# A change to a kernel

A Trainium2 kernel in raw Bass. Each change is traced through the code before it is run; then its result is given, and at the end why.

## The inputs

From the reference program:

~~~python
D_MODEL = 1024
BATCH = 1
SEQ = 512
DEPTH = 2
N_MIXERS = 2
EXPAND = 2
D_INNER = EXPAND * D_MODEL
CONV_WIDTH = 31
CONV_IN_PROJ = 3 * D_INNER
RET_HEADS = 4
RET_QK_DIM = D_MODEL // RET_HEADS
RET_V_DIM = D_INNER // RET_HEADS
RET_IN_PROJ = 2 * RET_HEADS * RET_QK_DIM + 2 * D_INNER
CHUNK = 128
ROPE_BASE = 10000.0
EPS = 1e-6
N_CONV_LAYERS = (DEPTH + 1) // 2
N_RET_LAYERS = DEPTH // 2
_first_inputs = first_inputs
_narrow_inputs = first_inputs
CTX_LEN = 256
GRID_W = 64
HEAD_DIM = 64
N_HEADS = 8
N_KV_HEADS = 2
GQA = N_HEADS // N_KV_HEADS
ATTN_WIDTH = N_HEADS * HEAD_DIM
KV_WIDTH = N_KV_HEADS * HEAD_DIM
WINDOW = 128
ATTN_BLOCK = 128
ATTN_SCALE = HEAD_DIM ** -0.5
CONV_WIDTH_2 = D_MODEL // 4
GM_WIDTH = D_MODEL // 4
GM_GROUPS = 4
GM_HEAD = GM_WIDTH // GM_GROUPS
MIX_WIDTH = ATTN_WIDTH + CONV_WIDTH_2 + GM_WIDTH
IN_WIDTH = ATTN_WIDTH + 2 * KV_WIDTH + 3 * CONV_WIDTH_2 + 2 * GM_WIDTH
N_GROUPS = 4
EXP_PER_GROUP = 8
TOP_K = 2
D_EXPERT = D_MODEL // 2
def setup_inputs(seed=0):
    out = dict(first_inputs(seed))
    for name, value in second_inputs(seed + 1).items():
        if name != "x":
            out[name + "_2"] = value
    return out
def setup_inputs(seed=0):
    import zlib
    import numpy as np
    out = dict(_drawn_inputs(seed))
    spreads = {}
    factors = {'attn_sink_2': 8.0, 'gm_bs_2': 8.0, 'b_rg_2': 5.139, 'b_re_2': 5.978}
    for name, (base, spread) in spreads.items():
        noise = np.random.default_rng([zlib.crc32(name.encode()), seed]).standard_normal(out[name].shape)
        drawn = base * np.exp(spread * noise) if base else spread * noise
        out[name] = __import__('jax').numpy.asarray(drawn.astype(out[name].dtype))
    for name, factor in factors.items():
        out[name] = (out[name] * factor).astype(out[name].dtype)
    return out
~~~

## The kernel

This version passes the check below. Parts that the changes do not touch are left out, as marked.

~~~python
from contextlib import ExitStack
import concourse.bass as bass
import numpy as np
from concourse import mybir
ALU = mybir.AluOpType
ACT = mybir.ActivationFunctionType
AX = mybir.AxisListType
F32 = mybir.dt.float32
I32 = mybir.dt.int32
P = 128
D = 1024
KD = D // P
S = 512
C = 256
TX, TC = S // P, C // P
T = TX + TC
DI = 2 * D
KI = DI // P
TAPS = 31
RH, RQK, RV = 4, 256, 512
# ... lines 21 to 29 left out
CW = 512
CHUNK = KD * CW
BIG = 1e30
LAYERS = 2
# ... lines 34 to 36 left out
XRES = 6 * CHUNK
TAB = XRES + T * D
TAB_N = 1600
SMALL = TAB + TAB_N
SMALL_N = 1024
# ... lines 42 to 44 left out
T_ID, T_TRI, T_BAND, T_ROPE, T_FREQ = 0, 128, 256, 1152, 1408
T_EI, T_BI, T_TOK, T_OFF = 1409, 1441, 1489, 1495
# ... lines 47 to 52 stand in the diff
    t[:, T_ID:T_ID + P] = np.eye(P)
    t[:, T_TRI:T_TRI + P] = i[:, None] < i[None, :]
# ... lines 55 to 60 left out
    tok = np.arange(S)
# ... lines 62 to 74 left out
    for l, n in enumerate((S + C, S)):
        t[:, T_OFF + E * l:T_OFF + E * (l + 1)] = (e % 2) * (E // 2 + 2 * n // SB + 1)
# ... lines 77 to 83 stand in the diff
        psum = ctx.enter_context(nc.psum_tensor("psum", [P, 8 * 512], F32))
        made = {}
        def sem(name):
            if name not in made:
                made[name] = ctx.enter_context(nc.semaphore(name))
            return made[name]
        def mem(at, n, parts=P):
            return arena[0:parts, at:at + n]
        def mem3(at, n, m, parts=P):
            return arena[0:parts, at:at + n * m].rearrange("p (n m) -> p n m", n=n)
        def bank(b, n=512, at=0):
            return psum[:, b * 512 + at:b * 512 + at + n]
        def bcast(ap, parts=P):
            return ap.partition_broadcast(parts)
        ident = mem(TAB + T_ID, P)
        tri = mem(TAB + T_TRI, P)
        xr = mem3(XRES, T, D)
        small = mem(SMALL, SMALL_N)
        stats = mem(SMALL + V_ST, SMALL_N - V_ST)
        mod = nc.dram_tensor("mod_rows", (2, LAYERS * 6 * D), F32, kind="Internal").ap()
# ... lines 104 to 122 left out
        def ada_rows(g, who):
            rows = arena[who:97 + who:32, W0 + 18944 + 384 * (g % 2):W0 + 18944 + 384 * (g % 2) + 384]
# ... lines 125 to 138 left out
        r_s = [mem(FREE2 + o, S - P * j) for j, o in enumerate((0, 512, 896, 1152))]
# ... lines 140 to 145 stand in the diff
        b_gmT = mem3(FREE2 + 3072, 2, T * P)
# ... lines 147 to 149 left out
        b_mod = [mem(W0 + D * j, D) for j in range(6)]
        b_ln = [mem(W0 + 6144 + D * j, D) for j in range(2)]
# ... lines 152 to 164 left out
        b_tmp = mem(W0 + 8192, D)
# ... lines 166 to 198 left out
        def full(l):
            return list(range(T)) if l == 0 else list(range(TX))
        NBS = [E // 2 + 2 * len(full(l)) * P // SB for l in range(LAYERS)]
        NR = [2 * (n + 1) for n in NBS]
        moe_in = [nc.dram_tensor(f"moe_in{l}", (len(full(l)) * P, D), F32, kind="Internal").ap() for l in range(LAYERS)]
# ... lines 204 to 218 left out
        RANGE = [(0, S, 1), (S, C, S + 3)]
# ... lines 220 to 230 left out
        def chain(eng, name):
            n = [0]
            s = sem(name)
            def link(ins):
                n[0] += 1
                ins.then_inc(s, 1)
                eng.wait_ge(s, n[0])
            return link
        o0, C0 = in_outputs(0), chunks_before(0, T)
        TOTAL = {
# ... lines 241 to 246 left out
            "meta": 1, "wr": 32, "ws": 16, "hx2_out": 16 * T,
# ... lines 248 to 258 stand in the diff
            return 2 * (i_ % (4 if q % 2 == 0 else 2))
        ADA_OUT = 128
        REUSED = [
            {"w1": ("cv_w0", 192), "w3": ("cv_w1", 192), "w2": ("const_in", 32), "gather": ("tok0", 64),
# ... lines 263 to 278 left out
        def rounds(eng, l, last, step, first=2):
# ... lines 280 to 308 left out
        S_B2 = []
# ... lines 310 to 327 left out
        def _(sp):
# ... lines 329 to 354 left out
            def load(n):
# ... lines 356 to 358 left out
                elif n >= 3:
                    name, count = stream_done[n - 3]
                    sp.wait_ge(sem(name), count)
                sp.dma_start(slot(n).rearrange("p (k c) -> p k c", k=stream[n].shape[1]), stream[n])\
# ... lines 363 to 368 stand in the diff
                    sp.wait_ge(sem("y_ready"), KI)
                    sp.dma_start(r_pos.bitcast(I32), bcast(a["positions"][0])).then_inc(sem("pos_in"), 16)
                    sp.dma_start(mem(W0 + 16384, RH * S), a["decay"]).then_inc(sem("pos_in"), 16)
# ... lines 372 to 374 left out
            for l in range(LAYERS):
                sp.dma_start(mem(SMALL + V_SINK + AH * l, AH), bcast(a["attn_sink"][l])).then_inc(sem("rows_in"), 16)
                sp.dma_start(mem(SMALL + V_RB + (NG + E) * l, NG + E), bcast(a["b_router"][l]))\
                    .then_inc(sem("rows_in"), 16)
            sp.wait_ge(sem("ri_dve"), 16)
            for t in range(TC):
# ... lines 381 to 405 stand in the diff
                for n in range(base if l == 0 else base + 3, base + 6):
                    load(n)
                sp.wait_ge(sem("at_o"), past("at_o", l) + 4 * nt)
                for who in ((0, 1) if l == 0 else (0,)):
# ... lines 410 to 414 left out
                kk = (KD, KD, KE)
# ... lines 416 to 426 stand in the diff
                    sp.dma_start(m_w[1][j], ws[j][:, kk[j]:2 * kk[j], :]).then_inc(moe(l, 1, what), 16)
# ... lines 428 to 432 left out
                def expert(s, i):
                    at = i + s * (NBS[l] + 1)
                    return (sp.value_load(g_be[0:1, bass.ds(at, 1)], min_val=0, max_val=E - 1),
                            sp.value_load(g_new[0:1, bass.ds(at, 1)], min_val=0, max_val=1))
                def load_step(s, i, early):
# ... lines 438 to 441 left out
                    if early >= 1:
                        e, new = expert(s, i)
# ... lines 444 to 449 stand in the diff
                        sp.sem_inc(sem("settled"), 1)
                sp.wait_ge(sem("m_done"), l + 1)
                for t in full(l):
# ... lines 453 to 464 stand in the diff
        def _(act):
            link = chain(act, "act_chain")
            def sum_squares(r, junk, ready):
# ... lines 468 to 470 left out
                act.activation(stats[:, 4:5], stats[:, 0:1], ACT.Copy).then_inc(sem("rms_ss"), 1)
            def root(r):
                act.wait_ge(sem("rms_ms"), past("rms_ms", r) + 1)
                act.activation(stats[:, 8:12], stats[:, 0:4], ACT.Sqrt).then_inc(sem("rms_sd"), 1)
# ... lines 475 to 480 left out
            sum_squares(0, mem(FREE2, D), lambda t: act.wait_ge(sem("x_in"), 16 * TX) if t == 0 else None)
# ... lines 482 to 495 left out
            act.activation(c_mean, bank(6), ACT.Copy).then_inc(sem("ln_act"), 1)
            act.sem_inc(sem("ln_sqadd"), 2)
# ... lines 498 to 505 left out
            with act.Fori(0, KI // 2) as i:
                for p in range(2):
                    act.wait_ge(sem("ln_n"), 2 * i + (p + 1))
                    act.wait_ge(sem("y_ready_tok"), 2 * i + (p + 1))
                    act.activation(c_tmp2[p], c_tmp[p], ACT.Silu,
                                   bias=small[:, bass.ds(i * 2 + (V_LNB + p), 1)],
                                   scale=small[:, bass.ds(i * 2 + (V_LNG + p), 1)]).then_inc(sem("ln_s"), 1)
# ... lines 513 to 518 stand in the diff
            for n in range(4, 12):
# ... lines 520 to 528 left out
            for h in range(RH):
                for t in range(TX):
                    act.wait_ge(sem("ra_o"), TX * h + t + 1)
                    link(act.activation(r_junk, bank(4 + t), ACT.Square, accum_out=stats[:, 16 + t:17 + t]))
                act.activation(stats[:, 28:29], stats[:, 16:17], ACT.Copy).then_inc(sem("ra_ss"), 1)
                act.wait_ge(sem("ra_ms"), h + 1)
# ... lines 535 to 548 stand in the diff
                    .then_inc(sem("row_sd"), 1)
# ... lines 550 to 557 stand in the diff
                        continue
# ... lines 559 to 563 left out
                    t0, tn, place = RANGE[part]
                    dst = b_cv[:, f, t0:t0 + tn] if kind == "cb" else b_u[:, f, place:place + tn]
                    act.activation(dst, bank(n % 8, tn), ACT.Copy).then_inc(sem("in_act"), 1)
                for i_, t in enumerate(tiles):
                    act.wait_ge(sem("qt"), past("qt", l) + i_ + 1)
                    act.activation(b_qT[:, :, t * P:(t + 1) * P], bank(6).rearrange("p (j n) -> p j n", j=4),
                                   ACT.Copy).then_inc(sem("qT"), 1)
                act.wait_ge(sem("gm_ve"), past("gm_ve", l) + 1)
                act.activation(stats[:, 190:190 + nt], stats[:, 184:184 + nt], ACT.Sqrt).then_inc(sem("gm_sd"), 1)
                act.wait_ge(sem("gm_t"), past("gm_t", l) + 1)
                for f in range(2):
                    act.activation(b_gmT[:, f, 0:S], bank(2 + f), ACT.Copy).then_inc(sem("gmT"), 1)
                    if l == 0:
                        act.activation(b_gmT[:, f, S:S + C], bank(4 + f, C), ACT.Copy).then_inc(sem("gmT"), 1)
# ... lines 578 to 594 left out
                def attended(i):
                    n = queries[i]
                    act.wait_ge(sem("at_pv"), past("at_pv", l) + chunks_before(l, i + 1))
                    for kv in range(KVH):
                        o = bank(6 + i % 2)[HD * kv:HD * kv + HD].rearrange("p (j a n) -> p j a n", a=2, n=P)
                        for h_ in range(2):
                            act.activation(b_att[HD * h_:HD * h_ + HD, 2 * kv:2 * kv + 2, n * P:(n + 1) * P],
                                           o[:, :, h_, :], ACT.Copy).then_inc(sem("at_o"), 1)
# ... lines 603 to 618 left out
                            sink_exp(i + 1)
# ... lines 620 to 628 stand in the diff
                act.activation(ge, ge, ACT.Exp).then_inc(sem("rt_act"), 1)
# ... lines 630 to 634 left out
                def first_half(s, i, early):
# ... lines 636 to 638 left out
                    act.activation(m_y[s][:, 0:CW], bank(4 * s + 3)[0:SB], ACT.Copy).then_inc(moe(l, s, "y"), 1)
# ... lines 640 to 647 left out
                for s in range(2):
# ... lines 649 to 659 stand in the diff
                    for t in range(TX):
                        m = pe.transpose(bank(6 + k % 2, P, t * P), xn[:, t, k * P:(k + 1) * P], ident)
                    m.then_inc(sem("rms_tp"), 1)
            transposes(0, c_xn)
            pe.wait_ge(sem("rms_hT"), past("rms_hT", 0) + KD)
# ... lines 665 to 715 left out
            pe.wait_ge(sem("rms_hT"), past("rms_hT", 1) + KD)
# ... lines 717 to 723 stand in the diff
                for j in range(4):
                    for k in range(KD):
# ... lines 726 to 730 left out
            def r_scores(h):
                for j in range(TX):
                    n = TX * h + j
                    if n >= 2:
                        pe.wait_ge(sem("ra_s"), n - 1)
# ... lines 736 to 740 left out
            def r_values(h):
                for i in range(TX):
                    pe.wait_ge(sem("ra_s"), TX * h + i + 1)
# ... lines 744 to 762 left out
            for h in range(1, RH):
                r_scores(h)
                r_turn(h - 1)
                r_values(h)
# ... lines 767 to 782 stand in the diff
                nt, base = len(tiles), S_B2[l]
                for i_ in range(T):
                    mod_transposes(2 * l, i_)
                pe.wait_ge(sem("hx_Ta"), past("hx_Ta", 2 * l) + T)
                pe.wait_ge(sem("hx_Td"), past("hx_Td", 2 * l) + T)
# ... lines 788 to 840 left out
                def scores(i, pair):
                    n = queries[i]
                    keys, first = att_keys(n), att_split(n)
# ... lines 844 to 910 left out
                        pe.wait_ge(sem("hx_Ta"), past("hx_Ta", 2 * l + 1) + i_)
                        pe.wait_ge(sem("hx_Td"), past("hx_Td", 2 * l + 1) + i_)
# ... lines 913 to 917 left out
                pe.wait_ge(sem("tok0"), past("tok0", l) + 16)
# ... lines 919 to 987 left out
        def _(dve):
# ... lines 989 to 1009 left out
            PER = TAPS + 2
            with dve.Fori(0, 4) as i:
                for s, p in ((0, 0), (0, 1), (1, 0), (1, 1)):
                    q = 2 * s + p
                    base = (4 * PER) * i + q * PER
# ... lines 1015 to 1024 left out
                    for j in range(TAPS):
# ... lines 1026 to 1028 left out
                        if j == 0:
                            ins = dve.tensor_scalar(acc, u, w[:, 0:1], w[:, TAPS:TAPS + 1], ALU.mult, ALU.add)
                        elif j == 1:
                            ins = dve.tensor_scalar(acc, u, w[:, 1:2], None, ALU.mult)
                        else:
                            ins = dve.scalar_tensor_tensor(out=acc, in0=u, scalar=w[:, j:j + 1], in1=acc,
# ... lines 1035 to 1063 left out
                        dve.tensor_tensor(xh, xh, bank(2 * t + hf), ALU.add).then_inc(sem("op_x"), 1)
            residual(0)
            dve.wait_ge(sem("op_x"), past("op_x", 0) + 8)
# ... lines 1067 to 1083 left out
            dve.sem_inc(sem("rot_arg"), 1)
            dve.wait_ge(sem("rot"), 2)
            for n in range(4):
                for j in range(2):
# ... lines 1088 to 1094 left out
                    link(dve.tensor_tensor(o1, o1, r_t[0], ALU.subtract))
                    link(dve.tensor_tensor(o2, b1, r_sin, ALU.mult))
# ... lines 1097 to 1102 stand in the diff
                    n = TX * h + j
                    dve.wait_ge(sem("ra_sc"), n + 1)
                    if h >= 1 and j == 0:
                        dve.wait_ge(sem("ra_o"), TX * h)
                    dve.tensor_tensor(r_s[j], bank(j % 2, S - P * j), r_decay[:, h, 0:S - P * j], ALU.mult)\
                        .then_inc(sem("ra_s"), 1)
# ... lines 1109 to 1127 left out
            for h in range(1, RH):
                r_decayed(h)
                r_gate(h - 1)
                r_norm(h)
# ... lines 1132 to 1145 stand in the diff
                    for hf in range(2):
                        link(dve.bn_stats(stats[:, 100 + 12 * i_ + 6 * hf:106 + 12 * i_ + 6 * hf],
                                          xr[:, tiles[i_], hf * CW:(hf + 1) * CW]))
                    link(dve.bn_aggr(stats[:, 172 + 2 * i_:174 + 2 * i_], stats[:, 100 + 12 * i_:112 + 12 * i_]))
                    dve.tensor_scalar(stats[:, 184 + i_:185 + i_], stats[:, 173 + 2 * i_:174 + 2 * i_], LN_EPS, None,
                                      ALU.add).then_inc(sem("row_ve"), 1)
                def norm(i_):
# ... lines 1153 to 1208 stand in the diff
                    def pair(x):
# ... lines 1210 to 1220 left out
                for n, (_, kind, w, who) in enumerate(outs):
# ... lines 1222 to 1240 left out
                    else:
                        f, part = w
                        t0, tn, place = RANGE[part]
# ... lines 1244 to 1275 left out
                for i_, t in enumerate(tiles):
                    dve.wait_ge(sem("gm_mm"), past("gm_mm", l) + i_ + 1)
                    for g in range(4):
                        ins = dve.scalar_tensor_tensor(
# ... lines 1280 to 1319 left out
                for i in range(nt):
                    nk, more = len(att_keys(queries[i])), i + 1 < nt
                    for c in range(nk):
# ... lines 1323 to 1329 left out
                        if more and c == min(nk, 3) - 1:
# ... lines 1331 to 1338 stand in the diff
                        cols = slice(hf * CW, (hf + 1) * CW)
                        dve.tensor_tensor(b_tmp[:, cols], bank(2 * (t % 4) + hf), b_mod[3 * (t >= TX)][:, cols],
                                          ALU.mult).then_inc(sem("ob_x"), 1)
# ... lines 1342 to 1348 stand in the diff
                    v = mem(o, n)
# ... lines 1350 to 1428 left out
                first, index = be[0:1, 0:nbl], mem(W0 + 18904, nbl, 1)
# ... lines 1430 to 1442 left out
                dve.wait_ge(sem("tok0"), past("tok0", l) + 32)
# ... lines 1444 to 1461 left out
                def second_half(s, i, early):
# ... lines 1463 to 1465 left out
                    dve.tensor_copy(m_y[s][:, CW:D], bank(4 * s + 3)[SB:P]).then_inc(moe(l, s, "y"), 1)
                def gate_step(s, i, early):
# ... lines 1468 to 1473 left out
                    dve.scalar_tensor_tensor(out=m_h[s], in0=m_sg[s], scalar=gate, in1=bank(4 * s)[0:SB],
# ... lines 1475 to 1480 stand in the diff
                for s in range(2):
# ... lines 1482 to 1488 stand in the diff
                    link(dve.tensor_tensor(y0, y0, y1, ALU.add))
                    link(dve.tensor_tensor(y0, y0, b_mod[int(t >= TX)], ALU.mult))
# ... lines 1491 to 1499 stand in the diff
            def ada_bias(g):
                for who in range(2):
                    pool.dma_start(ada_rows(g, who), ada_cols(a["b_ada"].rearrange("l n -> (l n)"), g))\
# ... lines 1503 to 1508 left out
            for g in range(8):
# ... lines 1510 to 1514 left out
                for who in range(2):
                    pool.dma_start(ada_cols(mod[who], g), ada_rows(g, who)).then_inc(sem(f"ada_out{g % 2}"), 16)
                if g + 2 < 8:
                    pool.wait_ge(sem(f"ada_out{g % 2}"), 32 * (g // 2 + 1))
                    ada_bias(g + 2)
            pool.sem_inc(sem("ln_sum"), 1)
            pool.sem_inc(sem("y_ready_tok"), 2)
            pool.sem_inc(sem("ln_s_tok"), 2)
            with pool.Fori(0, KI // 2) as i:
                for p in range(2):
                    pool.wait_ge(sem("ln_s"), 2 * i + (p + 1))
                    pool.sem_inc(sem("ln_s_tok"), 1)
                    pool.tensor_tensor(arena[:, bass.ds(i * 1024 + (c_c + 512 * p), S)], c_tmp2[p],
                                       arena[:, bass.ds(i * 1024 + (c_z + 512 * p), S)], ALU.mult)\
# ... lines 1529 to 1560 stand in the diff
                pool.dma_start(slot_tok[l].rearrange("(p n) o -> p n o", n=nr // 2), g_init[:, 0:nr // 2, :])\
                    .then_inc(sem("tok0"), 16)
                for s in range(2):
                    link(pool.memset(m_xs[s], 0.0))
                pool.wait_ge(sem("tok0"), past("tok0", l) + 16)
                pool.wait_ge(sem("dest"), past("dest", l) + 3)
                for i_ in range(nt):
                    for k in range(2):
                        pool.indirect_dma_start(out=slot_tok[l], in_=g_ids[:, 2 * i_ + k, :],
                                                out_offset=bass.IndirectOffsetOnAxis(g_dest[k][:, i_:i_ + 1], 0),
                                                in_offset=None).then_inc(sem("tok"), 16)
                pool.wait_ge(sem("tok"), past("tok", l) + 32 * nt)
                pool.dma_start(g_rows[0:nr], slot_tok[l].rearrange("(n p) o -> n p o", p=SB))\
                    .then_inc(sem("tok0"), 16)
                pool.wait_ge(sem("idx"), past("idx", l) + 2)
                pool.wait_ge(sem("hx2_out"), past("hx2_out", l) + 16 * nt)
                def settled():
                    pool.sem_inc(sem("settled"), 1)
                def gather(s, i, early):
                    row = i + s * (NBS[l] + 1)
                    rows = g_idx[:, 0, row:row + 1] if early < 3 else g_idx[:, 0, bass.ds(row, 1)]
# ... lines 1582 to 1590 left out
                def scatter(s, i, early):
                    row = i + s * (NBS[l] + 1)
                    rows = g_idx[:, 1, row:row + 1] if early < 1 else g_idx[:, 1, bass.ds(row, 1)]
# ... lines 1594 to 1626 left out
                for s in range(2):
                    pool.wait_ge(moe(l, s, "scatter"), count(l, s, "scatter", 16 * last[s] + 16))
                    settled()
# ... lines 1630 to 1636 stand in the diff
    cw = np.concatenate([np.asarray(conv_dw_w)[0], np.asarray(conv_dw_b)], 0)
    cw = cw.reshape(32, KI, P).transpose(2, 1, 0).reshape(P, 512)
    c = np.stack([np.asarray(c_2)[0], np.asarray(c_ctx_2)]).reshape(2, KD, P).transpose(2, 1, 0).reshape(P, 16)
    sc = np.asarray(conv_w_2).reshape(LAYERS, 3, 2, P).transpose(3, 0, 2, 1).reshape(P, 12)
# ... lines 1641 to 1643 left out
def kernel(**inputs):
    import numpy as _np
    import concourse.bacc as _bacc
    from concourse import mybir as _mybir
# ... lines 1648 to 1654 stand in the diff
                                        "ret_norm", "c_2", "c_ctx_2", "conv_w_2", "gm_bs_2"))),
# ... lines 1656 to 1671 left out
~~~

## The check

Each version is built for the chip and then run in the instruction-level simulator with its race detector on. The run must end, and the outputs must be finite and agree with the reference within bounds. A version can fail by a data race, a semaphore race, a deadlock, NaN or inf, wrong values, a read of memory that it has not written, or a refusal by the build. The simulator fills memory that was never written with NaN and refuses most reads of bytes that still belong to an earlier tile.

## Change 1, to the kernel above

~~~diff
--- before.py
+++ after.py
@@ -47,6 +47,8 @@
 V_CW, V_LNG, V_LNB, V_CN, V_RN, V_C, V_SC, V_GB = 0, 512, 528, 544, 552, 560, 576, 588
 V_N = 596
 V_SINK, V_RB, V_ST = 596, 612, 700
+V_MOD, V_LN, V_GB2 = 0, 192, 264
+KA = 5
 def tables():
     t = np.zeros((P, TAB_N), np.float32)
     i = np.arange(P)
@@ -77,7 +79,7 @@
     lower = (e[None, :] < e[:, None]) & (e[None, :] % 2 == e[:, None] % 2)
     lower = np.broadcast_to(lower.astype(np.float32), (P, E, E))
     return t, decay.astype(np.float32).reshape(P, RH * S), np.ascontiguousarray(lower).reshape(P, E * E)
-def build(nc, a, out, stop=None):
+def build(nc, a, out):
     ctx = ExitStack()
     with ctx:
         arena = ctx.enter_context(nc.sbuf_tensor("arena", [P, ARENA], F32))
@@ -140,6 +142,16 @@
         r_on = mem3(FREE2 + 1280, TX, RV)
         r_junk = mem(FREE2 + 3328, RV)
         f_g = mem(W0, D)
+        mod_cols = [arena[0:LAYERS * 6 * KD, XRES + TX * D + 1024 + P * who:XRES + TX * D + 1024 + P * who + P]
+                    for who in range(2)]
+        def mod_col(who, l, j):
+            at = V_MOD + LAYERS * 6 * KD * who + KD * (6 * l + j)
+            return small[:, at:at + KD]
+        def ln_col(n):
+            return small[:, V_LN + KD * n:V_LN + KD * (n + 1)]
+        def hx_cols(q, who):
+            at = V_GB2 + 2 * KD * (2 * q + who)
+            return small[:, at:at + KD], small[:, at + KD:at + 2 * KD]
         b_hxT = mem3(FREE2, KD, T * P)
         b_hx = mem3(FREE2 + 6144, T, D)
         b_att = mem3(FREE2, AH // 2, T * P)
@@ -248,11 +260,15 @@
         }
         TOTAL |= {"rms_ss": 1, "rms_ms": 1, "rms_sd": 1, "rms_xn": TX, "rms_tp": KD, "rms_hT": KD,
                   "op_mm": 8, "op_chunk": 3, "op_x": 8, "hx_t": T, "hx_Ta": T, "hx_Td": T, "hx_in": T,
-                  "mod_in": 16 * 12, "tok0": 32, "tok": 32 * T}
+                  "mod_in": 16 * 8, "tok0": 32, "tok": 32 * T}
         def past(name, rounds):
             return TOTAL[name] * rounds
         def past_rows(q):
             return T * min(q, 2) + TX * max(q - 2, 0)
+        def past_norm(q):
+            return (1, 1 + TX, 1 + TX + T, 1 + TX + 2 * T)[q]
+        def past_full(n):
+            return (0, TX, TX + T, 2 * TX + T, 3 * TX + T)[n]
         def mod_order(q):
             return [4, 5, 0, 1, 2, 3] if q == 0 else list(range(T)) if q < 3 else list(range(TX))
         def mod_bank(q, i_):
@@ -363,6 +379,11 @@
                     .then_inc(sem(f"st_w{n % 3}"), 16)
             for n in range(S_RIN):
                 load(n)
+            sp.dma_start(small[:, V_LN:V_LN + 9 * KD], a["ln_cols"]).then_inc(sem("cols_in"), 16)
+            for s in range(2):
+                sp.wait_ge(sem(f"ada_out{s}"), ADA_OUT)
+            for who in range(2):
+                sp.dma_start(mod_cols[who], mod[who].rearrange("(r n) -> r n", n=P)).then_inc(sem("cols_in"), 16)
             for n in range(S_RIN, S_ROUT):
                 if n == S_RIN + 1:
                     sp.wait_ge(sem("op_mm"), past("op_mm", 0) + 8)
@@ -381,25 +402,14 @@
                 sp.dma_start(xr[:, TX + t, :], a["ctx"][t * P:(t + 1) * P, :]).then_inc(sem("ctx_in"), 16)
             sp.wait_ge(sem("ra_o"), RH * TX)
             sp.dma_start(f_g, bcast(a["final_norm"])).then_inc(sem("fg_in"), 16)
-            if stop == 1:
-                sp.wait_ge(sem("fin_x"), TX)
-                for t in range(TX):
-                    sp.dma_start(out[t * P:(t + 1) * P, :], xr[:, t, :]).then_inc(sem("out"), 16)
-                sp.wait_ge(sem("out"), 16 * TX)
-                return
             def mod_row(l, who, j, place):
                 at = (6 * l + j) * D
                 sp.dma_start(b_mod[place], bcast(mod[who][at:at + D])).then_inc(sem("mod_in"), 16)
-            def first_rows(l):
-                for who, j, place in ((1, 0, 4), (1, 1, 5), (0, 0, 2), (0, 1, 3)):
-                    mod_row(l, who, j, place)
-            for s in range(2):
-                sp.wait_ge(sem(f"ada_out{s}"), 32 * 4)
-            first_rows(0)
             for l in range(LAYERS):
-                base = S_B2[l]
-                nt = len(full(l))
-                sp.wait_ge(sem("hx_in"), past("hx_in", 2 * l) + T)
+                base, tiles = S_B2[l], full(l)
+                nt = len(tiles)
+                if l >= 1:
+                    sp.wait_ge(sem("fin_x"), past_full(3))
                 sp.dma_start(b_wsT, a["gm_wsT"][l]).then_inc(sem("ws"), 16)
                 for j, k in enumerate(("ln1_g", "ln1_b")):
                     sp.dma_start(b_ln[j], bcast(a[k][l])).then_inc(sem("row_w"), 16)
@@ -416,11 +426,9 @@
                 sp.wait_ge(sem("ob_mm"), past("ob_mm", l) + 2 * nt)
                 for j, what in enumerate(("w1", "w3", "w2")):
                     sp.dma_start(m_w[0][j], ws[j][:, 0:kk[j], :]).then_inc(moe(l, 0, what), 16)
-                sp.wait_ge(sem("hx_in"), past("hx_in", 2 * l + 1) + nt)
-                for who in ((0, 1) if l == 0 else (0,)):
-                    mod_row(l, who, 5, who)
-                for j, k in enumerate(("ln2_g", "ln2_b")):
-                    sp.dma_start(b_ln[j], bcast(a[k][l])).then_inc(sem("row_w"), 16)
+                for i_, t in enumerate(tiles):
+                    sp.wait_ge(sem("hx_in"), past("hx_in", l) + i_ + 1)
+                    sp.dma_start(moe_in[l][t * P:(t + 1) * P, :], b_hx[:, t, :]).then_inc(sem("hx2_out"), 16)
                 sp.wait_ge(sem("lg_mm"), past("lg_mm", l) + nt)
                 sp.wait_ge(sem("hx2_out"), past("hx2_out", l) + 16 * nt)
                 for j, what in enumerate(("w1", "w3", "w2")):
@@ -444,6 +452,11 @@
                         sp.wait_ge(moe(l, s, "out"), count(l, s, "out", i))
                         weights(s, 2, "w2", e, new)
                 rounds(sp, l, last, load_step)
+                sp.wait_ge(sem("fin_x"), past_full(2 * l + 1) + nt)
+                for who in ((0, 1) if l == 0 else (0,)):
+                    mod_row(l, who, 5, who)
+                for j, k in enumerate(("ln2_g", "ln2_b")):
+                    sp.dma_start(b_ln[j], bcast(a[k][l])).then_inc(sem("row_w"), 16)
                 for s in range(2):
                     for what in ("w1", "w3"):
                         sp.wait_ge(moe(l, s, what), count(l, s, what, 16 * last[s] + 32))
@@ -453,12 +466,10 @@
                     sp.dma_start(c_y[t], moe_out[l][2 * P * t:2 * P * (t + 1), :].rearrange("(p k) d -> p k d", k=2))\
                         .then_inc(sem(f"cg{t}"), 16)
                 if l + 1 < LAYERS:
-                    sp.wait_ge(sem("mod_in"), past("mod_in", l) + 64 + 64 * (2 - l))
-                    first_rows(l + 1)
                     for n in range(S_B2[l + 1], S_B2[l + 1] + 3):
                         load(n)
             for t in range(TX):
-                sp.wait_ge(sem("row_x"), past_rows(3) + t + 1)
+                sp.wait_ge(sem("fin_x"), past_full(4) + t + 1)
                 sp.dma_start(out[t * P:(t + 1) * P, :], xr[:, t, :]).then_inc(sem("out"), 16)
             sp.wait_ge(sem("out"), 16 * TX)
         @block.scalar
@@ -513,6 +524,9 @@
             sum_squares(1, mem(FREE2, D), lambda t: act.wait_ge(sem("op_x"), past("op_x", 0) + 2 * (t + 1)))
             root(1)
             gain(1, c_hT, V_RN)
+            act.wait_ge(sem("cols_t"), 1)
+            act.activation(small[:, V_MOD:V_MOD + 2 * LAYERS * 6 * KD], bank(4, 2 * LAYERS * 6 * KD), ACT.Copy)\
+                .then_inc(sem("cols"), 1)
             act.wait_ge(sem("rot_arg"), 1)
             act.activation(r_cos, r_cos, ACT.Sin).then_inc(sem("rot"), 1)
             act.activation(r_sin, r_sin, ACT.Sin).then_inc(sem("rot"), 1)
@@ -535,14 +549,14 @@
                 act.activation(stats[:, 24:28], stats[:, 16:20], ACT.Sqrt).then_inc(sem("ra_sd"), 1)
             sum_squares(2, mem(W0 + D, D), lambda t: act.wait_ge(sem("op_x"), past("op_x", 1) + 2 * (t + 1)))
             root(2)
-            if stop == 1:
-                return
             def mod_copy(q, i_):
                 t = mod_order(q)[i_]
+                g, b = hx_cols(q, int(t >= TX))
                 act.wait_ge(sem("hx_t"), past("hx_t", q) + i_ + 1)
-                act.activation(b_hxT[:, 0:4, t * P:(t + 1) * P],
-                               bank(mod_bank(q, i_)).rearrange("p (k n) -> p k n", k=4), ACT.Copy)\
-                    .then_inc(sem("hx_Ta"), 1)
+                for k in range(KA):
+                    m = act.activation(b_hxT[:, k, t * P:(t + 1) * P], bank(mod_bank(q, i_) + k // 4, P, (k % 4) * P),
+                                       ACT.Identity, scale=g[:, k:k + 1], bias=b[:, k:k + 1])
+                m.then_inc(sem("hx_Ta"), 1)
             def row_root(q, i_):
                 act.wait_ge(sem("row_ve"), past_rows(q) + i_ + 1)
                 act.activation(stats[:, 190 + i_:191 + i_], stats[:, 184 + i_:185 + i_], ACT.Sqrt)\
@@ -550,8 +564,9 @@
             for l in range(LAYERS):
                 tiles, outs = full(l), in_outputs(l)
                 nt = len(tiles)
-                for i_ in range(T):
-                    mod_copy(2 * l, i_)
+                if l == 0:
+                    for i_ in range(T):
+                        mod_copy(0, i_)
                 act.wait_ge(sem("upad"), past("upad", l) + 1)
                 for n, (_, kind, w, who) in enumerate(outs):
                     if who != "act":
@@ -620,9 +635,7 @@
                 attended(nt - 1)
                 for i_ in range(nt):
                     row_root(2 * l, i_)
-                for i_, t in enumerate(tiles):
-                    act.wait_ge(sem("hx_in"), past("hx_in", 2 * l + 1) + i_ + 1)
-                    act.dma_start(moe_in[l][t * P:(t + 1) * P, :], b_hx[:, t, :]).then_inc(sem("hx2_out"), 16)
+                for i_ in range(nt):
                     mod_copy(2 * l + 1, i_)
                 act.wait_ge(sem("rt_dve"), past("rt_dve", l) + 1)
                 ge = mem(g_s, 6 * 4)[:, 0:4 * nt]
@@ -649,11 +662,22 @@
                     first_half(s, last[s], 1)
                 for i_ in range(nt):
                     row_root(2 * l + 1, i_)
+                    if l == 0 and i_ >= 3:
+                        mod_copy(2, i_ - 3)
+                if l == 0:
+                    for i_ in range(nt - 3, nt):
+                        mod_copy(2, i_)
         @block.tensor
         def _(pe):
             pe.wait_ge(sem("const_in"), 32)
             def transposes(r, xn):
                 pe.wait_ge(sem("rms_xn"), past("rms_xn", r) + TX)
+                if r == 1:
+                    pe.wait_ge(sem("cols_in"), 48)
+                    n = LAYERS * 6 * KD
+                    for who in range(2):
+                        m = pe.transpose(bank(4, n, n * who), mod_cols[who], ident[0:n, 0:n])
+                    m.then_inc(sem("cols_t"), 1)
                 for k in range(KD):
                     if k >= 2:
                         pe.wait_ge(sem("rms_hT"), past("rms_hT", r) + k - 1)
@@ -717,7 +741,9 @@
             for n in range(12):
                 pe.wait_ge(sem(f"st_w{(S_RIN + n) % 3}"), streamed(S_RIN + n))
                 w = slot_cols(S_RIN + n)
-                if 2 <= n < 6:
+                if n == 1:
+                    pe.wait_ge(sem("cols"), 1)
+                elif 2 <= n < 6:
                     pe.wait_ge(sem("ri_dve"), 4 * (n - 1))
                 elif n >= 6:
                     pe.wait_ge(sem("ri_act"), 4 * (n - 5))
@@ -767,16 +793,20 @@
             r_turn(RH - 1)
             pe.wait_ge(sem("ra_y"), RH * TX)
             out_product(1, S_ROUT, r_g, lambda k: None)
-            if stop == 1:
-                return
             def mod_transposes(q, i_):
                 t, n = mod_order(q)[i_], 4 if q % 2 == 0 else 2
-                pe.wait_ge(sem("hx_in"), past("hx_in", q) + (max(i_, 2) if q == 2 else i_) + 1)
+                if q == 0 and i_ == 0:
+                    pe.wait_ge(sem("ctx_in"), 16 * TC)
+                    pe.wait_ge(sem("op_x"), past("op_x", 1) + 8)
+                if q == 0:
+                    pe.wait_ge(sem("row_norm"), past_norm(q) + max(i_ - TC + 1, 0))
+                else:
+                    pe.wait_ge(sem("row_norm"), past_norm(q) + (max(i_, 2) if q == 2 else i_) + 1)
                 if i_ >= n:
                     pe.wait_ge(sem("hx_Ta"), past("hx_Ta", q) + i_ - n + 1)
                     pe.wait_ge(sem("hx_Td"), past("hx_Td", q) + i_ - n + 1)
                 for k in range(KD):
-                    m = pe.transpose(bank(mod_bank(q, i_) + k // 4, P, (k % 4) * P), b_hx[:, t, k * P:(k + 1) * P], ident)
+                    m = pe.transpose(bank(mod_bank(q, i_) + k // 4, P, (k % 4) * P), xr[:, t, k * P:(k + 1) * P], ident)
                 m.then_inc(sem("hx_t"), 1)
             for l in range(LAYERS):
                 tiles, outs = full(l), in_outputs(l)
@@ -1097,6 +1127,24 @@
                     dve.tensor_tensor(r_t[1], b2, r_cos, ALU.mult).then_inc(sem("rope"), 1)
                     dve.wait_ge(sem("rope"), 2 * (2 * n + j) + 2)
                     dve.tensor_tensor(o2, o2, r_t[1], ALU.add).then_inc(sem("ri_dve"), 2)
+            dve.wait_ge(sem("cols"), 1)
+            dve.wait_ge(sem("cols_in"), 48)
+            for q, l, sc, sh, n in ((0, 0, 1, 0, 8), (1, 0, 4, 3, 0), (2, 1, 1, 0, 2), (3, 1, 4, 3, 4)):
+                for who in range(2 if q < 3 else 1):
+                    g, b = hx_cols(q, who)
+                    scale, shift = mod_col(who, l, sc), mod_col(who, l, sh)
+                    if q == 0:
+                        link(dve.tensor_copy(b, shift))
+                    else:
+                        link(dve.scalar_tensor_tensor(out=b, in0=scale, scalar=1.0, in1=ln_col(n + 1),
+                                                      op0=ALU.add, op1=ALU.mult))
+                        link(dve.tensor_tensor(b, b, shift, ALU.add))
+                    if q == 0 and who == 1:
+                        link(dve.tensor_scalar(g, scale, 1.0, None, ALU.add))
+                    else:
+                        link(dve.scalar_tensor_tensor(out=g, in0=scale, scalar=1.0, in1=ln_col(n),
+                                                      op0=ALU.add, op1=ALU.mult))
+            dve.sem_inc(sem("row_norm"), 1)
             dve.wait_ge(sem("pos_in"), 32)
             def r_decayed(h):
                 for j in range(TX):
@@ -1132,14 +1180,11 @@
             r_gate(RH - 1)
             residual(1)
             rstd(2)
-            dve.wait_ge(sem("fg_in"), 16)
             dve.wait_ge(sem("op_x"), past("op_x", 1) + 8)
             for t in range(TX):
-                dve.scalar_tensor_tensor(out=xr[:, t, :], in0=xr[:, t, :], scalar=stats[:, 12 + t:13 + t],
-                                         in1=f_g, op0=ALU.mult, op1=ALU.mult).then_inc(sem("fin_x"), 1)
-            if stop == 1:
-                return
-            def finish_rows(q, tiles, first, mod_q, sc, free=None):
+                dve.tensor_scalar(xr[:, t, :], xr[:, t, :], stats[:, 12 + t:13 + t], None, ALU.mult)\
+                    .then_inc(sem("row_norm"), 1)
+            def finish_rows(q, tiles, first, mod_q, free=None):
                 nt = len(tiles)
                 def stats_of(i_):
                     first(i_, tiles[i_])
@@ -1153,56 +1198,69 @@
                     x_t = xr[:, tiles[i_], :]
                     dve.wait_ge(sem("row_sd"), past_rows(q) + i_ + 1)
                     link(dve.reciprocal(stats[:, 196 + i_:197 + i_], stats[:, 190 + i_:191 + i_]))
-                    link(dve.tensor_scalar(x_t, x_t, stats[:, 172 + 2 * i_:173 + 2 * i_],
-                                           stats[:, 196 + i_:197 + i_], ALU.subtract, ALU.mult))
-                    dve.tensor_tensor(x_t, x_t, b_ln[0], ALU.mult).then_inc(sem("row_n"), 1)
-                def mod_next(i_):
-                    dve.wait_ge(sem("row_x"), past_rows(q) + i_ + 1)
-                    if mod_q % 2 == 0:
-                        dve.wait_ge(sem("mod_in"), past("mod_in", mod_q // 2) + 64)
-                    if free and tiles[i_] >= TX:
+                    if mod_q is None:
+                        link(dve.scalar_tensor_tensor(out=x_t, in0=x_t, scalar=stats[:, 172 + 2 * i_:173 + 2 * i_],
+                                                      in1=b_ln[0], op0=ALU.subtract, op1=ALU.mult))
+                        dve.scalar_tensor_tensor(out=x_t, in0=x_t, scalar=stats[:, 196 + i_:197 + i_], in1=b_ln[1],
+                                                 op0=ALU.mult, op1=ALU.add).then_inc(sem("fin_x"), 1)
+                        return
+                    dve.tensor_scalar(x_t, x_t, stats[:, 172 + 2 * i_:173 + 2 * i_], stats[:, 196 + i_:197 + i_],
+                                      ALU.subtract, ALU.mult).then_inc(sem("row_norm"), 1)
+                def rows(i_):
+                    t = tiles[i_]
+                    if free and t >= TX:
                         free()
-                    modulated(tiles[i_], sc)
+                    dve.wait_ge(sem("row_norm"), past_norm(mod_q) + i_ + 1)
+                    dve.tensor_tensor(b_hx[:, t, :], xr[:, t, :], b_mod[4 if t >= TX else 1], ALU.mult)\
+                        .then_inc(sem("hx_scaled"), 1)
                 dve.wait_ge(sem("row_w"), 32 * (q + 1))
-                for i_ in range(nt - 1):
+                dve.wait_ge(sem("fin_x"), past_full(q) + (TX if q % 2 == 0 else nt))
+                for i_ in range(nt):
                     stats_of(i_)
                     if i_ >= 1:
                         norm(i_ - 1)
-                    if i_ >= 2 and mod_q is not None:
-                        mod_next(i_ - 2)
-                stats_of(nt - 1)
-                norm(nt - 2)
+                    if mod_q == 2 and i_ >= 4:
+                        mod_copy(mod_q, i_ - 4)
+                    elif free and 2 <= i_ < nt - 1:
+                        rows(i_ - 2)
                 if mod_q is None:
                     norm(nt - 1)
-                    return
-                mod_next(nt - 3)
-                mod_copy(mod_q, 0)
-                norm(nt - 1)
-                mod_copy(mod_q, 1)
-                mod_next(nt - 2)
-                mod_next(nt - 1)
-                for i_ in range(2, nt):
-                    mod_copy(mod_q, i_)
-            def modulated(t, sc):
-                dve.scalar_tensor_tensor(out=b_hx[:, t, :], in0=b_mod[sc[t >= TX]], scalar=1.0, in1=xr[:, t, :],
-                                         op0=ALU.add, op1=ALU.mult).then_inc(sem("hx_scaled"), 1)
+                elif mod_q == 2:
+                    mod_copy(mod_q, 2)
+                    norm(nt - 1)
+                    for i_ in range(3, nt):
+                        mod_copy(mod_q, i_)
+                else:
+                    mod_copy(mod_q, 0)
+                    norm(nt - 1)
+                    for i_ in range(1, nt):
+                        mod_copy(mod_q, i_)
+                    for i_ in range(nt - 3, nt):
+                        rows(i_)
             def mod_copy(q, i_):
                 t = mod_order(q)[i_]
+                g, b = hx_cols(q, int(t >= TX))
                 dve.wait_ge(sem("hx_t"), past("hx_t", q) + i_ + 1)
-                dve.tensor_copy(b_hxT[:, 4:8, t * P:(t + 1) * P],
-                                bank(mod_bank(q, i_) + 1).rearrange("p (k n) -> p k n", k=4)).then_inc(sem("hx_Td"), 1)
+                for k in range(KA, KD):
+                    ins = dve.tensor_scalar(b_hxT[:, k, t * P:(t + 1) * P],
+                                            bank(mod_bank(q, i_) + k // 4, P, (k % 4) * P),
+                                            g[:, k:k + 1], b[:, k:k + 1], ALU.mult, ALU.add)
+                ins.then_inc(sem("hx_Td"), 1)
             dve.wait_ge(sem("rows_in"), 64)
-            dve.wait_ge(sem("mod_in"), 64)
-            dve.wait_ge(sem("ctx_in"), 16 * TC)
-            for t in mod_order(0):
-                if t < TX:
-                    dve.wait_ge(sem("fin_x"), t + 1)
-                modulated(t, (3, 5))
             for i_ in range(T):
                 mod_copy(0, i_)
             for l in range(LAYERS):
                 tiles, outs = full(l), in_outputs(l)
                 nt = len(tiles)
+                if l == 0:
+                    dve.wait_ge(sem("fg_in"), 16)
+                for t in range(TX):
+                    x_t = xr[:, t, :]
+                    if l == 0:
+                        dve.tensor_tensor(x_t, x_t, f_g, ALU.mult).then_inc(sem("fin_x"), 1)
+                    else:
+                        link(dve.tensor_tensor(x_t, x_t, b_ln[0], ALU.mult))
+                        dve.tensor_tensor(x_t, x_t, b_ln[1], ALU.add).then_inc(sem("fin_x"), 1)
                 def rotate(dst, src, t, heads):
                     cos, sin = (mem(TAB + T_ROPE + 64 * t + 32 * j, 32).rearrange("p (f d) -> p f d", f=2)
                                 .unsqueeze(1).to_broadcast([P, heads, 2, 16]) for j in range(2))
@@ -1331,8 +1389,16 @@
                             sink_shift(i + 1)
                         if more and c == min(nk, 4) - 1:
                             weights(i + 1)
-                dve.wait_ge(sem("mod_in"), past("mod_in", l) + 64 + 48 * (2 - l))
+                dve.wait_ge(sem("mod_in"), past("mod_in", l) + 48 * (2 - l))
                 dve.wait_ge(sem("at_pv"), past("at_pv", l) + chunks_before(l, nt))
+                dve.wait_ge(sem("row_w"), 32 * (2 * l + 1))
+                for who in ((0, 1) if l == 0 else (0,)):
+                    scale, shift = b_mod[3 * who + 1], b_mod[3 * who + 2]
+                    link(dve.scalar_tensor_tensor(out=b_tmp, in0=scale, scalar=1.0, in1=b_ln[1],
+                                                  op0=ALU.add, op1=ALU.mult))
+                    link(dve.tensor_tensor(shift, shift, b_tmp, ALU.add))
+                    link(dve.scalar_tensor_tensor(out=scale, in0=scale, scalar=1.0, in1=b_ln[0],
+                                                  op0=ALU.add, op1=ALU.mult))
                 def add_product(i_, t):
                     for hf in range(2):
                         dve.wait_ge(sem("ob_mm"), past("ob_mm", l) + 2 * i_ + hf + 1)
@@ -1342,7 +1408,7 @@
                         dve.wait_ge(sem("ob_x"), past("ob_x", l) + 2 * i_ + hf + 1)
                         link(dve.scalar_tensor_tensor(out=xr[:, t, cols], in0=xr[:, t, cols], scalar=ALPHA,
                                                       in1=b_tmp[:, cols], op0=ALU.mult, op1=ALU.add))
-                finish_rows(2 * l, tiles, add_product, 2 * l + 1, (1, 4),
+                finish_rows(2 * l, tiles, add_product, 2 * l + 1,
                             lambda: dve.wait_ge(sem("ob_mm"), past("ob_mm", l) + 2 * nt))
                 def arr(o, *dims):
                     n = int(np.prod(dims))
@@ -1475,6 +1541,15 @@
                                              op0=ALU.mult, op1=ALU.mult).then_inc(moe(l, s, "hidden"), 1)
                     if early >= 1:
                         second_half(s, i - 1, early - 1)
+                    if early < 2:
+                        complete_rows(2 * i + s)
+                def complete_rows(n):
+                    for o in range(2 * nt * n // 4, 2 * nt * (n + 1) // 4):
+                        x_t = xr[:, tiles[o // 2], :]
+                        if o % 2 == 0:
+                            link(dve.tensor_tensor(x_t, x_t, b_ln[0], ALU.mult))
+                        else:
+                            dve.tensor_tensor(x_t, x_t, b_ln[1], ALU.add).then_inc(sem("fin_x"), 1)
                 for s in range(2):
                     rows_copied(s, 0, 0)
                 rounds(dve, l, last, gate_step)
@@ -1482,7 +1557,7 @@
                     hidden_copied(s, last[s], 1)
                 for s in range(2):
                     second_half(s, last[s], 1)
-                dve.wait_ge(sem("mod_in"), past("mod_in", l) + 64 + 64 * (2 - l))
+                dve.wait_ge(sem("mod_in"), past("mod_in", l) + 64 * (2 - l))
                 def combine(i_, t):
                     y0, y1 = c_y[t][:, 0, :], c_y[t][:, 1, :]
                     dve.wait_ge(sem(f"cg{t}"), 16 * (l + 1))
@@ -1491,9 +1566,9 @@
                     link(dve.scalar_tensor_tensor(out=xr[:, t, :], in0=xr[:, t, :], scalar=ALPHA, in1=y0,
                                                   op0=ALU.mult, op1=ALU.add))
                 if l + 1 < LAYERS:
-                    finish_rows(2 * l + 1, tiles, combine, 2 * l + 2, (3, 5))
+                    finish_rows(2 * l + 1, tiles, combine, 2 * l + 2)
                 else:
-                    finish_rows(2 * l + 1, tiles, combine, None, None)
+                    finish_rows(2 * l + 1, tiles, combine, None)
         @block.gpsimd
         def _(pool):
             link = chain(pool, "pool_chain")
@@ -1529,32 +1604,17 @@
                         .then_inc(sem("y_ready"), 1)
                     pool.wait_ge(sem("y_ready"), 2 * i + (p + 1))
                     pool.sem_inc(sem("y_ready_tok"), 1)
-            if stop == 1:
-                return
-            def add_bias(q, i_, t):
-                pool.wait_ge(sem("row_n"), past_rows(q) + i_ + 1)
-                pool.tensor_tensor(xr[:, t, :], xr[:, t, :], b_ln[1], ALU.add).then_inc(sem("row_x"), 1)
-            def add_shift(q, i_, sh):
-                t = mod_order(q)[i_]
-                pool.wait_ge(sem("hx_scaled"), past("hx_in", q) + i_ + 1)
-                pool.tensor_tensor(b_hx[:, t, :], b_hx[:, t, :], b_mod[sh[t >= TX]], ALU.add)\
-                    .then_inc(sem("hx_in"), 1)
-            def finish_rows(q, tiles, mod_q, sh):
-                pool.wait_ge(sem("row_w"), 32 * (q + 1))
-                for i_, t in enumerate(tiles):
-                    add_bias(q, i_, t)
-                    if i_ >= 1 and mod_q is not None:
-                        add_shift(mod_q, i_ - 1, sh)
-                if mod_q is not None:
-                    add_shift(mod_q, len(tiles) - 1, sh)
-            for i_ in range(T):
-                add_shift(0, i_, (2, 4))
             for l in range(LAYERS):
                 tiles = full(l)
                 nt = len(tiles)
                 nr = NR[l]
+                if l == 0:
+                    pool.wait_ge(sem("ra_s"), RH * TX)
                 pool.memset(b_u, 0.0).then_inc(sem("upad"), 1)
-                finish_rows(2 * l, tiles, 2 * l + 1, (2, 5))
+                for i_, t in enumerate(tiles):
+                    pool.wait_ge(sem("hx_scaled"), past("hx_in", l) + i_ + 1)
+                    pool.tensor_tensor(b_hx[:, t, :], b_hx[:, t, :], b_mod[5 if t >= TX else 2], ALU.add)\
+                        .then_inc(sem("hx_in"), 1)
                 link(pool.memset(g_init[:, :, 0:2], 4096))
                 link(pool.memset(g_init[:, :, 2], 0))
                 link(pool.memset(g_ones, 1.0))
@@ -1630,7 +1690,6 @@
                     pool.wait_ge(moe(l, s, "gather"), count(l, s, "gather", 16 * last[s] + 32))
                     settled()
                 pool.sem_inc(sem("m_done"), 1)
-                finish_rows(2 * l + 1, tiles, 2 * l + 2 if l + 1 < LAYERS else None, (2, 4))
 def vectors(conv_dw_w, conv_dw_b, conv_ln_g, conv_ln_b, conv_norm, ret_norm, c_2, c_ctx_2, conv_w_2, gm_bs_2):
     def cols(v):
         return np.asarray(v).reshape(-1, P).T
@@ -1648,7 +1707,9 @@
     from concourse.bass_utils import run_bass_kernel_spmd as _run
     v = {k: _np.asarray(x) for k, x in inputs.items()}
     tab, decay, lower = tables()
+    ln_cols = [v[k][l] for l in range(LAYERS) for k in ("ln1_g_2", "ln1_b_2", "ln2_g_2", "ln2_b_2")]
     arrays = {
+        "ln_cols": _np.ascontiguousarray(_np.concatenate([w.reshape(-1, P).T for w in ln_cols + [v["final_norm"]]], 1)),
         "x": v["x"][0], "ctx": v["ctx_2"][0], "positions": v["positions"], "tab": tab, "decay": decay,
         "lower": lower, "final_norm": v["final_norm"],
         "vec": vectors(*(v[k] for k in ("conv_dw_w", "conv_dw_b", "conv_ln_g", "conv_ln_b", "conv_norm",
~~~

### Trace

1. Hunks in order.
 - Constants: `V_MOD, V_LN, V_GB2 = 0, 192, 264` inside `small`, and `KA = 5`. The `stop` exits go.
 - Helpers: `mod_cols` (96 partitions, 256 columns in tile 5 of `xr`), `mod_col`, `ln_col`, `hx_cols`, `past_norm`, `past_full`.
 - SP: loads `ln_cols` and `mod_cols` on `cols_in`. `first_rows` is gone, `hx_in` waits become `fin_x`, `b_hx` is stored from SP, and the ln2 rows load after the rounds.
 - ACT: copies bank 4 into `small`. `mod_copy` becomes five scaled and biased columns, interleaved with `row_root`.
 - PE: transposes the modulation rows, then `xr` instead of `b_hx`, on `row_norm`.
 - DVE: builds the column scales, normalises in place, and applies LN affine later (`complete_rows`, `fin_x`).
 - Pool: of the row work keeps only the shift add, beside the `b_u` memset. The host adds `ln_cols`.

2. Columns of `small`. `V_CW` owns 0..511, the conv taps. `V_MOD` takes 192 columns (0..191), `V_LN` takes 72 (192..263). The highest `hx_cols` start is q=3, who=0: 264+96=360, ending at 376. Could `ln_cols` land while taps are read? SP first runs `for n in range(S_RIN): load(n)`, whose waits include consumption of earlier stream chunks (the table itself is left out). ACT's statistic `c_mean` precedes every `y`, so a wait on an output-projection chunk would place the taps in the past. Which chunk is waited on is not printed, so the table itself stays unverified.

3. `cols_in` is 16+32=48. PE and DVE both wait for 48, the full sum. Each `ada_out` parity receives 4 groups x 2 x 16 = 128 = `ADA_OUT`, and SP waits for that before reading `mod`. Pool finishes that loop before its `y` loop, so SP is not waiting on something behind itself in the printed order.

4. `mod_cols` is [96,128], transposed with `ident[0:96,0:96]` into 96 columns at 0 and at 96 of bank 4. Row r is (6l+j)*8+k, which matches `mod_col`. The ctx load that overwrites `xr` tile 5 follows `ri_dve` 16, which is behind these transposes on PE. PE at `n == 1` waits `cols`. ACT reaches that copy after `gain(1...)`, which needs only the eight groups of transposes PE issues before `n == 1`. No cycle.

5. Algebra of scales. Layer 0 entry: g=(1+scale)*final_norm for x, 1+scale for ctx, b=shift. For q=1, n=0 is ln1 of layer 0, n=2 is ln2 of layer 0, n=4 is ln1 of layer 1; the concatenation order is ln1_g, ln1_b, ln2_g, ln2_b, so each n and n+1 is a gain and its bias. ctx is computed for q<3, and q=3 has no ctx tiles. The row form for MoE forms shift += (1+scale)*ln_b before scale is replaced. Correct.

6. `row_norm`. DVE gives 1 after the chain, then 4, 6, 6, 4. `past_norm` is 1, 5, 11, 17. For q=0, trips 0 and 1 (ctx tiles) wait 1, trip 2 waits 2, trip 5 waits 5. For q=2, trips 0..2 wait 14 and trip 5 waits 17. All match.

7. `fin_x`. Layer 0: four from `f_g`, then six from `complete_rows`: 10. Layer 1: four (14), four (18), four from the last norm (22). `past_full` is 0, 4, 10, 14, 18. DVE waits 4, 10, 14, 18, each after its own increments. `complete_rows` for nt=6 covers o = 0..2, 3..5, 6..8, 9..11, and nt=4 two per call. It runs on `early < 2`. The body of `rounds` is left out; with `first=2` this fits two unrolled trips per s.

8. `mod_in`. Layer 0: 6 rows = 96 = 48*2, then 2 more = 128 = 64*2, the new total 16*8. Layer 1: 128+48, then 128+64. Correct. `row_w`: ln1 of layer 1 waits `fin_x` 14, after DVE has last read `b_ln`. ln2 waits 10 or 18, after `complete_rows`.

9. Interleaving for q=2. ACT: roots 0..3, copy 0, root 4, copy 1, root 5, copy 2, then 3..5. DVE at i_=4: norm(3), copy 0; i_=5: norm(4), copy 1; then copy 2, norm(5), copies 3..5. Copy 0 needs `row_norm` 14, that is norm(2), which DVE does at i_=3 from root 2. norm(4) needs root 4, behind copy 0 only. norm(5) needs root 5, behind copy 1. PE trip 4 needs one Ta and one Td, both available. No deadlock.

10. In that interleaving ACT writes `b_hxT` while DVE may still combine tiles 4 and 5. Does `c_y` lie under it? The address of `c_y` is left out. Because PE waits for norm(2) at least, the first four combines have ended, but tiles 4 and 5 rest on the unseen address.

11. WAR on `xr`. PE reads it for q=0, and DVE's `f_g` product follows all six `mod_copy(0)`, each waiting `hx_t`. For q=1 `complete_rows` follows the copies, for q=2 the layer 1 affine does too. `ctx_in` is now waited on PE, and DVE reaches ctx rows only through `hx_t`. Closed.

12. SP at layer 0 writes `b_ln` and `b_wsT` with no `hx_in` wait. It has passed `ra_o` RH*TX, so score and value products have ended, and `f_g` was already loaded at W0 on that ground. Pool's earlier `b_u` memset gets its own `ra_s` wait, the last DVE read of the decay rows. The remaining retention layout is left out.

13. `hx_scaled`: rows 0..nt-4 in the loop and nt-3..nt-1 after it, nt in all, in tile order. Pool counts past("hx_in", l): 0 then 6. SP's stores wait the same counts, `hx2_out` 16 each. Closed.

14. `KA = 5`. ACT reads k=0..4, DVE k=5..7. k=4 lies in `mod_bank + 1`, the same bank DVE reads, on all partitions, and both start on the same `hx_t`. Before, the split was at the bank edge. The Trainium skill (PSUM) says two engines in one bank and quadrant at once collide on silicon, reads against reads included. Would the check refuse it? Both are reads of disjoint columns, no value depends on their order, and PE waits both `hx_Ta` and `hx_Td` before reusing the bank. As a memory race there is no writer. Only a detector that models read/read bank collisions stops here; this stays the open point.

15. Operands: `tensor_scalar` takes one PSUM input and two fp32 [P,1] scalars, and `activation` with pointer scale and bias is legal on PSUM.

16. Every count, wait and formula traced agrees. The riskiest new access is the ACT and DVE reading of `mod_bank + 1`; its bank reuse is closed by the `hx_Ta` and `hx_Td` waits, and no write is unordered against it. The forecast is a pass, with a bank conflict as the main alternative.

Verdict before the run: it passes the check (chance of passing: 60 in 100).

### Result

The version failed with a data race.

~~~text
PsumBankConflict: PSUM bank conflict (core 0): DVE READ(psum) and the earlier Activation READ(psum) both use PSUM bank 1, partitions 0-31, and nothing orders them: the earlier instruction is Activation instruction #165 and engine DVE is only synchronized with Activation instructions through #160.
Prior Instruction I-1969 : ACT Activation out=[dt.float32@arena_set+15872:[[53184, 128], [1, 128]]] in=[dt.float32@psum_set+512:[[4096, 128], [1, 128]], dt.float32@arena_set+32612:[[53184, 128], [1, 1]], dt.float32@arena_set+32604:[[53184, 128], [1, 1]], 0] func=ActivationFunctionType.Identity  update:S[hx_Ta]++1
Current Instruction I-8231 : DVE TensorScalarPtr wait:S[hx_t]>=1 out=[dt.float32@arena_set+16640:[[53184, 128], [1, 128]]] in=[dt.float32@psum_set+640:[[4096, 128], [1, 128]], dt.float32@arena_set+32605:[[53184, 128], [1, 1]], dt.float32@arena_set+32613:[[53184, 128], [1, 1]]] op0=AluOpType.mult reverse0=False op1=AluOpType.add reverse1=False apply_transpose=False is_tensor_scalar_addr=False is_scalar_tensor_tensor=False is_tensor_tensor_scan=False negate_second_output=False 
~~~

## Trying a fix

Step 14 found it: Activation I-1969 reads `psum` from element 512 (k=4) while DVE I-8231 reads from 640 (k=5), both bank 1. `KA = 5` set it off. Each bank needs one reader, so the split belongs at four columns, for both `mod_copy` functions.

~~~diff
--- before.py
+++ after.py
@@ -49,5 +49,5 @@
 V_SINK, V_RB, V_ST = 596, 612, 700
 V_MOD, V_LN, V_GB2 = 0, 192, 264
-KA = 5
+KA = 4
 def tables():
     t = np.zeros((P, TAB_N), np.float32)
~~~

With `KA = 4` ACT reads only `mod_bank` and DVE only `mod_bank + 1`, in every round, and the two column ranges still cover all eight. Each trip still gives one `hx_Ta` and one `hx_Td`, so no count moves. The risk is a second fault that the first hid: the address of `c_y` under `b_hxT`, or PE reusing banks 0 to 3 before the `ob` products are read, both resting on left-out lines. A pass is likelier. Chance of passing: 77 in 100.

The patched version passed the check.

The run confirms that `KA = 4` removes the reported conflict and that no fault behind it shows in the simulator; the patched version was not run on a chip. The patch cures the fault: it adds no wait, and ACT and DVE still work in parallel on separate banks. It gives up the split of five columns to three. Both copies take the constant, so no second line needs mending. The forecast's "Each bank needs one reader" is stricter than the rule: two readers may share a bank if a semaphore orders them or if they read different quadrants. Here neither holds, since both read all 128 partitions and nothing orders them. The two risks in the forecast rested on left-out lines.

## Why change 1 failed

The deciding rule is in the Trainium skill's PSUM page: two engines may not access one bank × quadrant at once, reads against reads and disjoint columns included. Before the change the split at `b_hxT[:, 0:4, ...]` and `b_hxT[:, 4:8, ...]` gave each engine its own bank. The fault is real on a chip too where the reads overlap in time: the page reports `PSUM_COLLISION` for this pair, mostly with wrong data for the readers.

The trace in hindsight. Step 14 found the exact pair and cited the rule, then discounted it while leaving it as the open point: "As a memory race there is no writer. Only a detector that models read/read bank collisions stops here". The result shows that the check has such a detector and counts the conflict as a data race. Step 14's reason that PE waits for both `hx_Ta` and `hx_Td` protects only bank reuse; it orders nothing between the two readers. Its "no value depends on their order" holds only when one read ends before the other starts; when they overlap, the page says that the readers mostly get wrong data, even with disjoint columns and no writer. Step 16 again weighed only writes: "no write is unordered against it" is true but does not settle a conflict of two reads.

Step 9 ends "No deadlock"; the patched version's pass bears that out in the simulator. Step 10 left `c_y` against `b_hxT` open; the patched version has the same order there and passed, though the address itself stays unseen.

Step 12 says `f_g` was loaded at W0 "on that ground". The diff shows that load right after the `ra_o` wait, so this holds. Step 15's operand check stands.

To carry over. When work on one PSUM tile is split between ScalarE and VectorE, check that the split falls on a bank boundary or a 32-partition quadrant boundary, or that a semaphore orders the two; two unordered reads of one bank and quadrant conflict even in disjoint columns.
